# A change to a kernel

A Trainium2 kernel in raw Bass. Each change is traced through the code before it is run; then its result is given, and at the end why.

## The inputs

From the reference program:

~~~python
D_MODEL = 1024
BATCH = 1
SEQ = 256
DEPTH = 1
CHUNK = 64
N_META = 16
Q_BLOCK = 128
HEAD_DIM = 64
ROPE_DIM = HEAD_DIM // 4
ROPE_THETA = 500000.0
SB_HEADS = 8
DSA_HEADS = 8
KV_LATENT = 128
NOPE_DIM = HEAD_DIM - ROPE_DIM
IDX_HEADS = 8
IDX_DIM = 64
TOPK_MAX = 256
N_GROUPS = 4
EXP_PER_GROUP = 8
N_EXPERTS = N_GROUPS * EXP_PER_GROUP
TOP_E = 2
D_EXPERT = 512
EXPERT_BLOCK = 128
NORM_EPS = 1e-6
SB_W = SB_HEADS * HEAD_DIM
DSA_W = DSA_HEADS * HEAD_DIM
SPLITS = (SB_W, SB_W, SB_W, DSA_W, KV_LATENT, ROPE_DIM, IDX_HEADS * IDX_DIM, IDX_DIM, IDX_HEADS, D_MODEL, D_MODEL)
IN_WIDTH = 3 * SB_W + DSA_W + KV_LATENT + ROPE_DIM + IDX_HEADS * IDX_DIM + IDX_DIM + IDX_HEADS + 2 * D_MODEL
DEPTH_2 = 2
PAD = Q_BLOCK - N_META
N_A_LAYERS = DEPTH_2 // 2
N_B_LAYERS = DEPTH_2 - N_A_LAYERS
RMS_EPS = 1e-6
GN_EPS = 1e-5
ROPE_THETA_2 = 10000.0
MASK_VALUE = -1e30
RET_HEADS = 4
RET_QK_DIM = D_MODEL // RET_HEADS
RET_V_DIM = 2 * D_MODEL // RET_HEADS
MLA_HEADS = 8
def setup_inputs(seed=0):
    out = dict(first_inputs(seed))
    for name, value in second_inputs(seed + 1).items():
        if name != "x":
            out[name + "_2"] = value
    return out
def setup_inputs(seed=0):
    import zlib
    import numpy as np
    out = dict(_drawn_inputs(seed))
    spreads = {}
    factors = {'norm_ffn_g': 2.832,
     'b_group': 8.0,
     'b_router': 6.598,
     'norm_mix_g_2': 4.588,
     'norm_ffn_g_2': 4.977,
     'ret_gn_g_2': 8.0,
     'mla_norm_kv_g_2': 8.0,
     'mla_kv_a_norm_g_2': 8.0,
     'mla_q_a_norm_g_2': 8.0,
     'final_g_2': 2.786}
    for name, (base, spread) in spreads.items():
        noise = np.random.default_rng([zlib.crc32(name.encode()), seed]).standard_normal(out[name].shape)
        drawn = base * np.exp(spread * noise) if base else spread * noise
        out[name] = __import__('jax').numpy.asarray(drawn.astype(out[name].dtype))
    for name, factor in factors.items():
        out[name] = (out[name] * factor).astype(out[name].dtype)
    return out
~~~

## The kernel

This version passes the check below. Parts that the changes do not touch are left out, as marked.

~~~python
from contextlib import ExitStack
import numpy as np
import concourse.bass as bass
from concourse import mybir
F32 = mybir.dt.float32
F32R = mybir.dt.float32r
I32 = mybir.dt.int32
ALU = mybir.AluOpType
ACT = mybir.ActivationFunctionType
AX = mybir.AxisListType
P = 128
D = 1024
META = 16
SEQ = 256
# ... lines 15 to 21 left out
NG, EPG = 4, 8
NE = NG * EPG
DE = 512
TOP_E = 2
WIN = 32
NT = SEQ // P
OVER = SEQ * TOP_E // WIN
ITEMS = NE + OVER
RH = 4
RV = 512
RET_FROM = (0, 80, 208)
DEC_AT = (0, 272, 464)
DECW = 528
FB = 22
EPS = 1e-6
GN_EPS = 1e-5
BIG = 1e30
KEY_TILES = [(0, 128), (128, 112), (240, 32)]
KEY_COLS = [(0, 128), (128, 128), (240, 32)]
QRY_TILES = [(16, 144), (144, 272)]
SB_COLS = [(0, 16, 256), (256, 128, 144), (400, 240, 32)]
SBW = 432
# ... lines 44 to 49 stand in the diff
          ("w_in_qi", 32), ("w_in_ga", 32), ("w_in_ga", 32), ("w_in_gb", 32), ("w_in_gb", 32),
          ("w_up_a", 32), ("w_up_b", 32), ("w_o", 32), ("w_o", 32)]
         + [("ret_qk", 32)] * 4 + [("ret_v", 32)] * 4 + [("ret_gate", 32)] * 4 + [("ret_o", 32)] * 4
         + [("up0", 32)] * 11 + [("down0", FB)] * 8
         + [("kv_c", 32), ("kr_qa", 32), ("qa_rest", 24), ("kv_a", 32), ("q_r", 24), ("q_a", 24),
            ("kv_b", 32), ("q_b", 24)] + [("mla_o", 32)] * 2
         + [("up1", 32)] * 11 + [("down1", FB)] * 8)
FIRST_SLAB = {}
for _n, (_name, _b) in enumerate(SLABS):
    FIRST_SLAB.setdefault(_name, _n)
N_FIRST = FIRST_SLAB["ret_qk"]
MLA_STEPS = [(h, t) for h in range(HEADS) for t in range(2)]
MLA_KEYS = [144, T]
MLA_FILL = {0: ("qn2",), 1: ("qn3",), 2: ("kn4", "kn5"), 3: ("kn6", "kn7"), 4: ("vb0",), 5: ("qn4",), 6: ("vb1",),
# ... lines 64 to 71 left out
UNITS += [("za", 8, 1, "dve"), ("zb", 8, 1, "dve"), ("wo", 8, 2, "dve"),
          ("utok", 4, 0, "act"), ("accum", 4, 0, "dve"), ("even", 1, 0, "dve"),
          ("rqk", 16, 4, "dve"), ("rv", 12, 4, "act"), ("gate", 16, 4, "dve"), ("ro", 16, 0, "act"),
# ... lines 75 to 83 left out
UNIT0 = {}
# ... lines 85 to 88 left out
    UNIT0[_name] = len(FREED)
# ... lines 90 to 103 left out
def program(nc, a, out):
    base0 = 16512
    top = 229368
    def place(name, shape, offset, dt=F32):
        return nc.alloc_sbuf_tensor_at(name, [P] + shape, dt, offset=offset)
# ... lines 109 to 112 left out
    XPT = [place(f"expert_w{i}", [4096], base0 + 16384 * i) for i in range(6)]
    at = base0 + 114688
    fixed = {}
    for name, shape in [("H", [KB, T]), ("ident", [P]), ("ones", [P]), ("rot", [P]), ("cosw", [T]), ("sinw", [T]), ("gains", [N_GAINS]), ("rs", [T])]:
        fixed[name] = place(name, shape, at)
        at += -(-4 * int(np.prod(shape)) // 32) * 32
    H, ident, ones, rot, cosw, sinw, gains, rs = fixed.values()
    BND_AT = base0 + 114688 + 4 * (KB * T + 3 * P)
    SCORE_AT = at - 4 * T
    R0 = at
# ... lines 123 to 128 left out
    def region(name, shape, off, dt=F32):
        assert R0 + off + 4 * int(np.prod(shape)) <= top, (name, R0 + off + 4 * int(np.prod(shape)) - top)
        return place(name, shape, R0 + off, dt)
    XPT += [region("expert_w6", [4096], 0), place("expert_w7", [4096], base0 + 98304),
# ... lines 133 to 175 left out
    ZH = region("ZH", [KB, T], 0, F32R)
    ZL = region("ZL", [KB, T], 8 * B, F32R)
    ZT = region("ZT", [4, T], 17408)
    UM = region("UM", [KB, T], 43392)
    UTOK = region("UTOK", [NT, D], 35200)
    XW = region("XW", [KB, 2 * WIN], 72064)
    PERM = region("PERM", [NT, 2 * WIN], 17280)
    GT = [region(f"GT{i}", [SEQ], 17792 + 1024 * i) for i in range(2)]
    SG = [region(f"SG{i}", [P], 19840 + 512 * i) for i in range(2)]
    HID = [region(f"HID{i}", [P], 20864 + 512 * i) for i in range(2)]
    GT2 = [region(f"GT2{i}", [SEQ], 33152 + 1024 * i) for i in range(2)]
    HT = [region(f"HT{i}", [P], 21888 + 512 * i) for i in range(2)]
    YS = [region(f"YS{i}", [2 * P], 22912 + 1024 * i) for i in range(2)]
    ROWS = region("ROWS", [4, SEQ], 24960)
# ... lines 190 to 202 stand in the diff
    small["WRT"] = region("WRT", [KB, 36], 55680 + 12288 + 8 * WIN)
    utri = small["utri"]
    TBL = region("TBL", [ITEMS + 2], ro, I32)
    ro += -(-4 * (ITEMS + 2) // 32) * 32
    UMT = region("UMT", [KB, T], 55680)
    UMA = region("UMA", [T], 64384)
    RQ = region("RQ", [8, T], 17408)
    RK = region("RK", [8, T], 26112)
    RVV = [region(f"RV{h}", [3, RV], 34816 + 6144 * h) for h in range(RH)]
    GATE = region("GATE", [16, T], 59392)
    DEC = [region(f"DEC{i}", [DECW], 76800 + 4 * DECW * i) for i in range(3)]
    R1 = region("R1", [2, T], 76800)
    R2 = region("R2", [2, T], 78976)
    GSIG = [region(f"GSIG{i}", [T], 81152 + B * i) for i in range(2)]
# ... lines 217 to 262 left out
    NEG2 = region("NEG2", [sum(MLA_KEYS)], 74304)
# ... lines 264 to 267 left out
    with ExitStack() as ctx:
# ... lines 269 to 276 left out
        lo_done = sem("lo_done")
        unit_done = sem("unit_done")
        freed = {"act": sem("freed_act"), "dve": sem("freed_dve")}
        act_step, dve_step, pool_step = sem("act_step"), sem("dve_step"), sem("pool_step")
        const_in, norm_in, h_in, h_in2, sb_in, bnd_in, dsa_in, moe_in, tab2_in, meta2_in, mla_in = (
            sem(x) for x in ("const_in", "norm_in", "h_in", "h_in2", "sb_in", "bnd_in", "dsa_in", "moe_in", "tab2_in", "meta2_in", "mla_in"))
# ... lines 283 to 297 left out
        xp_full = [sem(f"xp_full{i}") for i in range(9)]
# ... lines 299 to 314 left out
        hi_piece, lo_piece = sem("hi_piece"), sem("lo_piece")
# ... lines 316 to 339 left out
        def _(sp):
            def load(dst, src, s):
                sp.dma_start(dst, src).then_inc(s, 16)
            def slab(n):
                if n >= 3:
                    sp.wait_ge(lo_done, n - 2)
                if FIRST_SLAB["ret_v"] <= n - 3 < FIRST_SLAB["ret_gate"]:
                    sp.wait_ge(unit_done, UNIT0["rv"] + 3 * (n - 3 - FIRST_SLAB["ret_v"]) + 1)
# ... lines 348 to 351 left out
            first_part = lambda t, us, half: t.rearrange("p (u h c) -> p u h c", u=4, h=2)[:, us, half, :]
            first_load = lambda us, half, s: load(first_part(RAW[0][:], us, half),
                                                  first_part(a["w_in_qa"][0], us, half), s)
# ... lines 355 to 373 left out
            sp.wait_ge(lo_done, 10)
            load(ADM[:], a["adm"], dsa_in)
            load(WUV[:], a["w_uv"], dsa_in)
            load(WUK[:], a["w_uk"], dsa_in)
            sp.wait_ge(rot_done, 10)
            load(BND[:], a["bound"], bnd_in)
            sp.wait_ge(sb_yd, PAIRS)
            slab(11)
            sp.wait_ge(kv_mm, 7)
            sp.wait_ge(ix_neg, 2)
            slab(12)
            sp.wait_ge(yb_mm, 4)
            slab(13)
            def expert(e, s):
                load(XPT[3 * s][:], a["w13"][e, 0], xp_full[3 * s])
                load(XPT[3 * s + 1][:], a["w13"][e, 1], xp_full[3 * s + 1])
# ... lines 390 to 406 stand in the diff
            load(XPT[7][:], a["w13"][2, 1], xp_full[7])
# ... lines 408 to 418 stand in the diff
                sp.wait_ge(xy_done, e - 2)
                load(XPT[3 * x + 2][:], a["w2"][e], xp_full[3 * x + 2])
            sp.wait_ge(tbl_done, 1)
            items = sp.value_load(TBL[0:1, ITEMS:ITEMS + 1], min_val=NE // 2, max_val=ITEMS // 2) * 2
            with sp.Fori(8, items, 2) as i:
                for s in range(2):
                    x = 1 - s
                    e = sp.value_load(TBL[0:1, bass.ds(i + s, 1)], min_val=0, max_val=NE - 1)
                    sp.wait_ge(xh_done, i + (s - 1))
                    expert(e, x)
                    sp.wait_ge(xy_done, i + (s - 1))
                    load(XPT[3 * x + 2][:], a["w2"][e], xp_full[3 * x + 2])
            for q in range(4):
                c = slice(1024 * q, 1024 * q + 1024)
# ... lines 433 to 436 left out
            sp.wait_ge(xh_done, items)
            slab(N_FIRST + 1)
            sp.wait_ge(moe_hidden, 1)
# ... lines 440 to 443 left out
            sp.wait_ge(rqk_done, 8)
# ... lines 445 to 449 left out
            sp.wait_ge(gate_t, 16)
            decay(2)
            sp.wait_ge(st_done, 3)
# ... lines 453 to 460 left out
            for half in range(2):
                k = slice(4 * half, 4 * half + 4)
                sp.wait_ge(out_done[half], 4)
                load(out[:, k, :], OUT[:, k, META:], stored)
            sp.wait_ge(stored, 32)
        @block.tensor
        def _(pe):
# ... lines 468 to 471 left out
            def product(g, n, at_, nk, xh, xl, ready={}, c0=0, bank=None):
# ... lines 473 to 482 left out
                mm.then_inc(unit_done, 1)
            def slab_ready(n):
                pe.wait_ge(lo_done, n + 1)
            def token_major(g, n, nk, width, col, xh, xl, t0):
# ... lines 487 to 492 left out
                mm.then_inc(unit_done, 1)
            def token_tail(g, n):
# ... lines 495 to 499 left out
                mm.then_inc(unit_done, 1)
# ... lines 501 to 509 left out
            def products_as_split(g, count, n, nk, xh, xl, parts, c0=0, before=lambda k: None):
# ... lines 511 to 514 left out
                for k, u in order:
# ... lines 516 to 526 left out
                    if k == nk - 1:
                        mm.then_inc(unit_done, 1)
# ... lines 529 to 549 left out
            for half in range(2):
                for u in range(4):
                    if half == 0 and u < 3:
                        pe.wait_ge(lo_first, u + 1)
                    elif half == 1 and u == 0:
                        pe.wait_ge(lo_first, 4)
                    elif half == 1 and u == 2:
                        slab_ready(0)
                    for k in range(4 * half, 4 * half + 4):
# ... lines 559 to 565 left out
                    if half == 1:
                        mm.then_inc(unit_done, 1)
# ... lines 568 to 623 left out
            def sb_later(p):
                pe.wait_ge(sb_sp, p + 1)
                for s in range(2):
                    x, spl = sbank(2 * (p % 2) + s), SB_L[p % 2][:, s, :]
                    pe.matmul(x[:, 0:SBW], negu[:], spl, start=False, stop=False, skip_group_check=True)
                    for j, (c, q, w) in enumerate(SB_COLS):
                        for jj in range(j + 1, 3):
                            c2, q2, w2 = SB_COLS[jj]
                            mm = pe.matmul(x[:, c + q2 - q:c + q2 - q + w2], negones[:], spl[:, c2:c2 + w2],
# ... lines 633 to 751 left out
            def gated_unit(m):
# ... lines 753 to 763 left out
                mm.then_inc(unit_done, 1)
# ... lines 765 to 772 left out
                    gated_unit(i // 2 - 1)
                else:
                    pe.wait_ge(sb_yd, PAIRS)
                    keep_busy(turn_bank(0), 3)
                if i % 4 == 2 and i >= 6:
                    dsa_weighted(i // 4 - 1)
                dsa_turned(i)
                dsa_turned(i + 1)
            dsa_weighted(3)
            gated_unit(7)
            attn[0] += len(DSA_STEPS)
            slab_ready(11)
            products_as_split(UNIT0["zb"], 2, 11, 4, lambda k: YBH[:, k, :], lambda k: YBL[:, k, :], None, META,
                              lambda k: pe.wait_ge(yb_done, k + 1))
            for m in range(2, 8):
# ... lines 788 to 794 stand in the diff
                for t in range(NT):
                    mm = pe.matmul(sbank(1)[:, 36 * t:36 * t + 36], UM[:, k, META + P * t:META + P * t + P],
                                   small["WRT"][:, k, :], start=(k == 0 and t == 0), stop=(k == KB - 1),
                                   skip_group_check=True)
                summed[0] += 1
                if k < KB - 1:
                    return
                pe.wait_ge(sq_first, KB - 1 + KB - 2)
                for t in range(NT):
                    pe.matmul(sbank(1)[:, 72 + t:73 + t], UMA[:, META + P * t:META + P * t + P],
                              ones[:, 0:1], start=False, stop=False, skip_group_check=True)
                pe.wait_ge(sq_done, summed[0])
                for t in range(NT):
                    mm = pe.matmul(sbank(1)[:, 72 + t:73 + t], UMT[:, k, META + P * t:META + P * t + P],
                                   ones[:, 0:1], start=False, stop=True, skip_group_check=True)
# ... lines 810 to 813 left out
            for n in (12, 13):
                if n == 12:
                    slab_ready(n)
                for u in range(4):
                    m = 4 * (n - 12) + u
                    if 4 <= m < 7:
                        pe.wait_ge(lo_piece, 9 + u + 1)
                    elif m == 7:
                        slab_ready(n)
                    if m == 0:
                        products_as_split(UNIT0["wo"], 2, n, KB, lambda k: ZH[:, k, :], lambda k: ZL[:, k, :], None, META,
                                          summed_gates)
                    elif m > 1:
                        product(UNIT0["wo"] + m, n, 8 * u, KB, lambda k: ZH[:, k, :], lambda k: ZL[:, k, :], c0=META)
# ... lines 828 to 834 left out
            for t in range(NT):
                q0 = META + P * t
                for half in range(2):
                    g = UNIT0["utok"] + 2 * t + half
                    bank_free(g)
                    for k in range(4):
                        mm = turn(gbank(g)[:, k * P:(k + 1) * P], UM[:, 4 * half + k, q0:q0 + P], P, P, k == 0)
                    mm.then_inc(unit_done, 1)
            MM, CC, CB, TA = (small[x] for x in ("MM", "CC", "CB", "TA"))
# ... lines 844 to 848 left out
            for t in range(NT):
                mm = pe.matmul(sbank(2)[0:NE, 0:1], MM[:, t, :], ones[:, 0:1], start=(t == 0), stop=(t == NT - 1))
            mm.then_inc(rank_done, 1)
            keep_busy(sbank(0), 2)
            for t in range(NT):
                c = slice(NE * t, NE * t + NE)
# ... lines 855 to 857 left out
                mm = pe.matmul(sbank(3)[:, c], utri[:], MM[:, t, :], start=(t == 0), stop=True,
# ... lines 859 to 861 left out
            pe.matmul(sbank(1)[:, 0:NE], CB[0:NE, :], utri[0:NE, 0:NE], start=True, stop=True,
                      skip_group_check=True)
            pe.matmul(sbank(1)[0:NE, NE:NE + 1], utri[0:NE, 0:NE], CC[0:NE, 1:2], start=False, stop=False,
                      skip_group_check=True)
            pe.matmul(sbank(1)[0:NE, NE:NE + 1], ident[0:NE, 0:NE], CC[0:NE, 1:2], start=False, stop=True,
                      skip_group_check=True).then_inc(rank_done, 1)
            def dispatch(first=False):
                for k in range(KB):
# ... lines 870 to 872 left out
                    for t in range(NT):
                        mm = pe.matmul(bank[:, 2 * WIN * k:2 * WIN * (k + 1)], UTOK[:, t, k * P:(k + 1) * P],
                                       PERM[:, t, :], start=(k in ((0, 4) if first else (0,)) and t == 0),
                                       stop=(t == NT - 1), skip_group_check=True)
                mm.then_inc(xd_done, 2)
            pe.wait_ge(freed["act"], FREED[UNIT0["utok"] + 3][1])
            keep_busy(sbank(0), 7)
            pe.wait_ge(perm_done, 2)
            pe.wait_ge(rank_free, 1)
            dispatch(True)
            pe.wait_ge(rt_m, 3)
            pe.matmul(sbank(2)[0:1, 0:OVER + 1], ones[0:NE, 0:1], TA[0:NE, 0:OVER + 1], start=True, stop=True)\
                .then_inc(rank_done, 1)
            def rows():
                pe.wait_ge(diag_done, NT)
                for t in range(NT):
                    pe.matmul(sbank(3 - 3 * t)[:, 0:4 * P], ones[:], DIAG[:, t, :, :], start=True, stop=True)\
                        .then_inc(rows_done, 1)
            def buffers(i, s):
# ... lines 892 to 904 stand in the diff
                                           XW[:, 4 * half + k, WIN * s:WIN * s + WIN],
                                           XPT[3 * x + half][:, (4 * k + j) * 2 * P:(4 * k + j + 1) * 2 * P],
                                           start=(half == 0 and k == 0), stop=(half == 1 and k == 3),
                                           skip_group_check=True)
                    if first and half == 0:
                        mm.then_inc(xh_half, 1)
                mm.then_inc(xh_done, 1)
            def turned(i, s):
                pe.wait_ge(xhid_done, i + (s + 1))
                pe.matmul(PS[:, 5 + s, 2 * P:3 * P], HID[s][:], ident[:], start=True, stop=True,
                          skip_group_check=True).then_inc(xtr_done, 1)
            def outputs(i, s):
# ... lines 917 to 923 stand in the diff
                                       XPT[3 * x + 2][:, (4 * c + j) * 2 * P:(4 * c + j + 1) * 2 * P],
                                       start=(c == 0), stop=(c == 3), skip_group_check=True)
                mm.then_inc(xy_done, 1)
            def combine(i, s, first=False):
                pe.wait_ge(xye_done, i + (s + 3))
                pe.wait_ge(gt_done, i + (s + 1))
                for b in range(2):
                    for j in range(4):
                        r = slice(WIN * j, WIN * j + WIN)
                        mm = pe.matmul(gbank(j)[:, SEQ * b:SEQ * b + SEQ], YS[s][r, P * b:P * b + P], GT[s][r, :],
                                       start=(first and b == 0), stop=True, skip_group_check=True)
                mm.then_inc(xc_done, 1)
            pe.wait_ge(xw_half, 1)
            hidden(0, 0, True)
            pe.wait_ge(tbl_done, 1)
            last = pe.value_load(TBL[0:1, ITEMS + 1:ITEMS + 2], min_val=NE - 2, max_val=ITEMS - 2)
# ... lines 940 to 950 left out
            pe.nop().then_inc(unit_done, 5)
# ... lines 952 to 981 left out
            def first_units(us, k):
# ... lines 983 to 985 left out
                for u in us:
# ... lines 987 to 990 left out
                    if k == KB - 1:
                        mm.then_inc(unit_done, 1)
# ... lines 993 to 1000 left out
            for k in range(KB):
                if k % 4 == 0:
                    pe.wait_ge(lo_piece, 13 + k // 4)
# ... lines 1004 to 1006 left out
            pe.wait_ge(lo_piece, 15)
# ... lines 1008 to 1011 left out
            for h in range(1, RH):
                if h > 1:
                    slab_ready(n + h)
                for u in range(4):
                    if h == 1 and u < 3:
                        pe.wait_ge(lo_piece, 15 + u + 1)
# ... lines 1018 to 1054 left out
            def ret_out(k0, k1):
# ... lines 1056 to 1060 left out
                for k in range(k0, k1):
# ... lines 1062 to 1066 left out
                    for u in range(2):
# ... lines 1068 to 1072 left out
                        if k == 15:
                            mm.then_inc(unit_done, 1)
            def ret_values(h, units=range(4)):
                pe.wait_ge(st_done, 3 * (h + 1))
                for v in units:
                    g = UNIT0["ro"] + 4 * h + v
# ... lines 1079 to 1083 left out
                    mm.then_inc(unit_done, 1)
# ... lines 1085 to 1220 left out
            def mla_weighted(h):
# ... lines 1222 to 1234 left out
                pe.matmul(o[:, P:2 * P], VM[0:32, 2, c], pt[0:32, 4 * P:5 * P], start=False, stop=True,
                          skip_group_check=True).then_inc(unit_done, 1)
            def out_part(u, k0, k1):
# ... lines 1238 to 1247 left out
                if k1 == KB:
                    mm.then_inc(unit_done, 1)
# ... lines 1250 to 1282 left out
        def _(act):
# ... lines 1284 to 1288 left out
            def loads(n):
                alone = n % 3 == 0 or (n % 3 == N_FIRST % 3 and n > N_FIRST)
                return 16 * (n // 3 + (0 if alone else 1))
            def hi(n):
                act.wait_ge(raw_full[n % 3], loads(n))
                if n >= 2:
                    act.wait_ge(unit_done, SLAB_UNITS[n - 2])
                w = SLABS[n][1] * P
                act.activation(WH[n % 2][:, 0:w], raw(n)[:, 0:w], ACT.Copy).then_inc(hi_done, 1)
            def read_out(g, dst, func=ACT.Copy, rows=slice(0, P), cols=slice(0, T), bank=None, **kw):
                act.wait_ge(unit_done, g + 1)
# ... lines 1300 to 1302 left out
            def hi_part(n, q):
                if n == N_FIRST:
                    act.wait_ge(raw_first[q], 16 * 2)
                elif q == 0:
                    act.wait_ge(raw_full[n % 3], loads(n))
                    act.wait_ge(unit_done, SLAB_UNITS[n - 2])
# ... lines 1309 to 1340 left out
            first_part = lambda t, us, half: t[:].rearrange("p (u h c) -> p u h c", u=4, h=2)[:, us, half, :]
            def first_hi(us, half):
                return act.activation(first_part(WH[0], us, half), first_part(RAW[0], us, half), ACT.Copy)
# ... lines 1344 to 1362 left out
            act.wait_ge(raw_full[1], loads(1))
# ... lines 1364 to 1409 left out
            act.wait_ge(lo_done, 9)
# ... lines 1411 to 1475 left out
            act.wait_ge(lo_done, 11)
# ... lines 1477 to 1516 left out
            act.activation(small["ROOT"][:], ones[:, 0:1], ACT.Sqrt)
            for m in range(KB):
                square_of_sum(UMT, "wo", m, META)
            norms[0] += 1
            act.wait_ge(ssq_done, norms[0])
            root_mean(small["RSC"][:], sbank(1)[:, 72:72 + NT], D, "eps").then_inc(std_done, 1)
            act.wait_ge(rt_gd, 1)
            for t in range(NT):
                for half in range(2):
                    c = slice(512 * half, 512 * half + 512)
                    read_out(UNIT0["utok"] + 2 * t + half, UTOK[:, t, c], cols=slice(0, 512),
                             scale=small["RSC"][:, t:t + 1])
            for j, tile in enumerate(("GE", "M2")):
                act.wait_ge(rt_exp, j + 1)
                act.activation(small[tile][:], small[tile][:], ACT.Exp).then_inc(rt_gd, 1)
# ... lines 1532 to 1555 left out
            last = act.value_load(TBL[0:1, ITEMS + 1:ITEMS + 2], min_val=NE - 2, max_val=ITEMS - 2)
# ... lines 1557 to 1628 left out
            def ret_read(h):
                if h >= 2:
                    act.wait_ge(gr_done, h - 1)
                for v in range(4):
                    g = UNIT0["ro"] + 4 * h + v
                    if h >= 2:
                        act.wait_ge(rlo_done, 4 * (h - 2) + v + 1)
                    act.wait_ge(unit_done, g + 1)
# ... lines 1637 to 1685 left out
            def latent(g, k, hi_tile, gain, c):
                act.wait_ge(unit_done, g + 1)
# ... lines 1688 to 1708 left out
            def values(g, j, c):
                if j < 2:
                    read_out(g, VM[:, j, c], cols=slice(0, 512), scale=RCOL[:, j:j + 1])
                else:
                    read_out(g, VM[0:32, j, c], rows=slice(96, P), cols=slice(0, 512), scale=RCOL[96:P, j:j + 1])
            for j in range(3):
                values(UNIT0["va_m"] + j, j, slice(0, 512))
# ... lines 1716 to 1726 left out
            for i, (h, t) in enumerate(MLA_STEPS):
# ... lines 1728 to 1730 left out
                if t == 0 and h >= 2:
                    act.wait_ge(unit_done, UNIT0[f"om{h - 2}"] + 1)
# ... lines 1733 to 1740 left out
                for name in MLA_FILL.get(i, ()):
                    if name[:2] == "vb":
                        values(UNIT0[name], int(name[2:]), slice(512, 1024))
# ... lines 1744 to 1766 left out
        def _(dve):
# ... lines 1768 to 1772 left out
            def lo(n):
                dve.wait_ge(hi_done, n + 1)
                w = SLABS[n][1] * P
                dve.tensor_tensor(wl_of(n)[:, 0:w], raw(n)[:, 0:w], WH[n % 2][:, 0:w].bitcast(F32),
                                  ALU.subtract).then_inc(lo_done, 1)
            pieces = [0]
            def lo_part(n, q):
                if q < 3:
                    pieces[0] += 1
                    dve.wait_ge(hi_piece, pieces[0])
# ... lines 1783 to 1787 left out
                ins.then_inc(lo_done if q == 3 else lo_piece, 1)
# ... lines 1789 to 1796 left out
            def add_to_h(g, m, c0=0):
                dve.wait_ge(unit_done, g + 1)
                freeing(dve.tensor_tensor(H[:, m, c0:], gbank(g)[:, c0:T], H[:, m, c0:], ALU.add))
            def bc(ap, shape):
                return ap.broadcast_to(shape)
# ... lines 1802 to 1809 left out
            def lo_of_first(n, q):
# ... lines 1811 to 1815 left out
                dve.tensor_tensor(WL[n][:, c], RAW[n][:, c], WH[n][:, c].bitcast(F32),
                                  ALU.subtract).then_inc(lo_first if q < 3 else lo_done, 1)
# ... lines 1818 to 1820 left out
            first_part = lambda t, us, half: t[:].rearrange("p (u h c) -> p u h c", u=4, h=2)[:, us, half, :]
            def first_lo(us, half):
                return dve.tensor_tensor(first_part(WL[0], us, half), first_part(RAW[0], us, half),
                                         first_part(WH[0], us, half).bitcast(F32), ALU.subtract)
# ... lines 1825 to 1836 left out
            first_lo(slice(2, 4), 1).then_inc(lo_done, 1)
# ... lines 1838 to 1928 left out
            dve.wait_ge(unit_done, SLAB_UNITS[9])
            key_mask(0)
            attn = [0]
            def split_out(g, rows, dh, dl, n=T):
                dve.wait_ge(unit_done, g + 1)
# ... lines 1934 to 1954 left out
            def gated_out(m):
                dve.wait_ge(unit_done, UNIT0["za"] + m + 1)
# ... lines 1957 to 1980 left out
            for m in range(8):
                g = UNIT0["zb"] + m
                dve.wait_ge(unit_done, g + 1)
# ... lines 1984 to 1986 left out
                    dve.wait_ge(z_lo, m - 3)
                freeing(dve.tensor_tensor(ZT[:, m % 4, META:], gbank(g)[:, META:T], GB[:, m, META:], ALU.mult))
                dve.wait_ge(freed["dve"], FREED[g][1])
                dve.tensor_tensor(ZT[:, m % 4, META:], ZT[:, m % 4, META:], GA[:, m, META:], ALU.add).then_inc(z_done, 1)
                if m < 4:
                    lo_part(12, m)
            lo_part(13, 0)
            for m in range(8):
                add_to_h(UNIT0["wo"] + m, m, META)
                c = GAINS["ffn"] + m
                dve.wait_ge(freed["dve"], FREED[UNIT0["wo"] + m][1])
                dve.tensor_scalar(UM[:, m, META:], H[:, m, META:], gains[:, c:c + 1], None, ALU.mult).then_inc(nrm_done, 1)
                if m < 3:
                    lo_part(13, m + 1)
# ... lines 2001 to 2007 stand in the diff
            for t in range(NT):
                ins = dve.scalar_tensor_tensor(out=LG[:, t, :], in0=sbank(1)[:, 36 * t:36 * t + 36], scalar=RSC[:, t:t + 1],
                                               in1=q["RB"][:], op0=ALU.mult, op1=ALU.add)
            link(ins)
            lg, le = LG[:, :, 0:NG], LG[:, :, NG:NG + NE]
            def first_max(dst, src, n, desc, top_):
                tmp = q["GTMP"] if n == NG else q["ET"]
                link(dve.tensor_reduce(top_[:], src, AX.X, ALU.max))
                link(dve.tensor_tensor(tmp[:], src, bc(top_[:].unsqueeze(2), [P, NT, n]), ALU.is_ge))
                link(dve.tensor_tensor(tmp[:], tmp[:], bc(desc.unsqueeze(1), [P, NT, n]), ALU.mult))
                link(dve.tensor_reduce(q["TM"][:], tmp[:], AX.X, ALU.max))
                link(dve.tensor_tensor(dst[:], bc(desc.unsqueeze(1), [P, NT, n]),
                                       bc(q["TM"][:].unsqueeze(2), [P, NT, n]), ALU.is_equal))
            first_max(q["OG"], lg, NG, q["DESC"][:, 0:NG], q["GM"])
            dve.tensor_tensor(q["GE"][:], lg, bc(q["GM"][:].unsqueeze(2), [P, NT, NG]), ALU.subtract)\
                .then_inc(rt_exp, 1)
            link(dve.tensor_scalar(q["OG"][:], q["OG"][:], -1.0, BIG, ALU.add, ALU.mult))
            for t in range(NT):
                ins = dve.tensor_tensor(q["EM"][:, t, :].rearrange("p (g e) -> p g e", g=NG),
                                        le[:, t, :].rearrange("p (g e) -> p g e", g=NG),
                                        bc(q["OG"][:, t, :].unsqueeze(2), [P, NG, EPG]), ALU.add)
            link(ins)
            first_max(q["O1"], q["EM"][:], NE, q["DESC"][:, NG:NG + NE], q["M1"])
# ... lines 2031 to 2033 left out
            first_max(q["O2"], q["EM"][:], NE, q["DESC"][:, NG:NG + NE], q["M2"])
            dve.tensor_tensor(q["MM"][:], q["O1"][:], q["O2"][:], ALU.add).then_inc(rt_m, 1)
            dve.tensor_tensor(q["M2"][:], q["M2"][:], q["M1"][:], ALU.subtract).then_inc(rt_exp, 1)
            CC, TA, TF, IO = q["CC"], q["TA"], q["TF"], q["IOTA"]
            DST, GATES, EBASE, CODE = q["DST"], q["GATES"], q["EBASE"], q["CODE"]
            e = slice(0, NE)
            dve.wait_ge(rank_done, 1)
            link(dve.tensor_copy(CC[e, 0:1], sbank(2)[e, 0:1]))
            link(dve.tensor_scalar(q["N7"][e, :], q["THR"][e, :], CC[e, 0:1], None, ALU.is_lt))
# ... lines 2043 to 2045 left out
            rank = sbank(3)[:, 0:NT * NE].rearrange("p (t e) -> p t e", t=NT)
            CHO, OVR, BASE = q["CHO"], q["OVR"], q["BASE"]
            dve.wait_ge(rank_done, 2)
            dve.tensor_tensor(CODE[:], rank, bc(EBASE[:, 0, :].unsqueeze(1), [P, NT, NE]), ALU.add)
# ... lines 2050 to 2059 left out
            link(dve.tensor_tensor(q["BK"][:], sbank(1)[:, 0:NE], EBASE[:, 1, :], ALU.add))
            for c in range(2):
                ins = dve.tensor_tensor(OVR[:, c], OVR[:, c], bc(q["BK"][:].unsqueeze(1), [P, NT, NE]), ALU.mult)
# ... lines 2063 to 2065 left out
            def window(pair):
                for t in range(NT):
                    dve.tensor_scalar(PERM[:, t, :], IO[:], DST[:, 0, t:t + 1], None, ALU.is_equal)\
                        .then_inc(perm_half, 1)
                for t in range(NT):
# ... lines 2071 to 2075 left out
            link(dve.tensor_copy(CC[e, 2:3], sbank(1)[e, NE:NE + 1]))
            link(dve.tensor_scalar(TA[e, 0:OVER], IO[e, 0:OVER], CC[e, 2:3], None, ALU.is_ge))
            dve.tensor_copy(TA[e, OVER:OVER + 1], CC[e, 1:2]).then_inc(rt_m, 1)
            dve.wait_ge(rt_gd, 3)
            link(dve.tensor_reduce(q["PG"][:], q["GE"][:], AX.X, ALU.add))
# ... lines 2081 to 2084 left out
            for t in range(NT):
# ... lines 2086 to 2089 left out
            dve.wait_ge(diag_done, NT)
# ... lines 2091 to 2093 left out
            link(dve.tensor_copy(TF[0:1, 0:NE], IO[0:1, 0:NE]))
            link(dve.tensor_scalar(TF[0:1, NE:ITEMS], sbank(2)[0:1, 0:OVER], float(NE - 1), None, ALU.min))
            link(dve.tensor_copy(CC[0:1, 6:7], sbank(2)[0:1, OVER:OVER + 1]))
            link(dve.tensor_scalar(TA[0:1, 0:OVER // 2], IO[0:1, 0:OVER:2], CC[0:1, 6:7], None, ALU.is_lt))
            link(dve.tensor_reduce(TF[0:1, ITEMS:ITEMS + 1], TA[0:1, 0:OVER // 2], AX.X, ALU.add))
            link(dve.tensor_scalar(TF[0:1, ITEMS:ITEMS + 1], TF[0:1, ITEMS:ITEMS + 1], float(NE // 2), None, ALU.add))
            link(dve.tensor_scalar(TF[0:1, ITEMS + 1:ITEMS + 2], TF[0:1, ITEMS:ITEMS + 1], 2.0, -2.0, ALU.mult, ALU.add))
            dve.tensor_copy(TBL[0:1, :], TF[0:1, :]).then_inc(tbl_done, 1)
# ... lines 2102 to 2104 left out
            def weights(i, s):
                dve.wait_ge(xc_done, i + (s + 1))
                dve.wait_ge(slot_done, i + (s + 1))
                dve.scalar_tensor_tensor(out=GT[s][:], in0=ROWS[:, 0, :], scalar=q["SLOT"][:, 0:1],
                                         in1=ROWS[:, 2, :], op0=ALU.is_equal, op1=ALU.mult).then_inc(gt_half, 1)
                dve.scalar_tensor_tensor(out=GT2[s][:], in0=ROWS[:, 1, :], scalar=q["SLOT"][:, 0:1],
                                         in1=ROWS[:, 3, :], op0=ALU.is_equal, op1=ALU.mult).then_inc(gt_half, 1)
                dve.wait_ge(gt_half, i * 2 + (2 * s + 2))
                dve.tensor_scalar(q["SLOT"][:], q["SLOT"][:], float(WIN), None, ALU.add).then_inc(slot_done, 1)
# ... lines 2114 to 2119 left out
            last = dve.value_load(TBL[0:1, ITEMS + 1:ITEMS + 2], min_val=NE - 2, max_val=ITEMS - 2)
# ... lines 2121 to 2128 left out
            for t in range(NT):
# ... lines 2130 to 2132 left out
            dve.wait_ge(rows_read, NT)
# ... lines 2134 to 2182 left out
            for h in range(RH):
                for p in range(2):
                    g = UNIT0["rqk"] + 4 * h + 2 * p
                    b = g % 4
                    dve.wait_ge(unit_done, g + 2)
# ... lines 2188 to 2216 left out
            def weigh(h):
                dve.wait_ge(dec_in[h % 3], 16 * (h // 3 + 1))
                if h >= 2:
                    dve.wait_ge(unit_done, UNIT0["ro"] + 4 * (h - 1))
# ... lines 2221 to 2227 left out
            for s in range(4):
                for u in range(4):
                    j = 4 * s + u
                    g = UNIT0["gate"] + j
                    dve.wait_ge(unit_done, g + 1)
# ... lines 2233 to 2244 left out
            for h in range(RH):
# ... lines 2246 to 2250 left out
                dve.wait_ge(freed["act"], FREED[UNIT0["ro"] + 4 * h + 3][1])
# ... lines 2252 to 2275 left out
            def ffn(layer, c0=0):
# ... lines 2277 to 2280 left out
                for p in range(FB):
                    g = UNIT0[f"up{layer}"] + 2 * p
                    ft, fu = FT[p % 2][:, c0:], FU[p % 2][:, c0:]
                    dve.wait_ge(unit_done, g + 1)
# ... lines 2285 to 2287 left out
                    dve.wait_ge(unit_done, g + 2)
# ... lines 2289 to 2293 left out
            def scaled_sum(layer, s, c0=0):
                g = UNIT0[f"down{layer}"] + s
                dve.wait_ge(unit_done, g + 1)
# ... lines 2297 to 2322 left out
            dve.wait_ge(unit_done, UNIT0["krq"] + 1)
# ... lines 2324 to 2335 left out
            def scaled_out(g, dst, t, c):
                dve.wait_ge(unit_done, g + 1)
# ... lines 2338 to 2416 left out
        def _(pool):
# ... lines 2418 to 2461 left out
            pool.tensor_tensor(XM[:], H[:, :, 0:META], gains[:, c2:c2 + KB].unsqueeze(2).broadcast_to([P, KB, META]),
# ... lines 2463 to 2486 left out
            pool.tensor_tensor(XT[:], H[:, :, 240:272], GFG[:].unsqueeze(2).broadcast_to([P, KB, 32]), ALU.mult)\
                .then_inc(xt_done, 1)
            accumulate(NACC1, lambda m: SQ3[:, m, :], 8, None, META)
            for h in range(RH):
# ... lines 2491 to 2494 left out
                pool.tensor_copy(RKE[h % 2][:].rearrange("p b (j c) -> p b j c", j=4),
                                 RK[:, 2 * h:2 * h + 2, 240:272].unsqueeze(2).broadcast_to([P, 2, 4, 32]))\
# ... lines 2497 to 2528 left out
def constants():
    f4 = np.float32
# ... lines 2531 to 2536 left out
    c["c_negu"] = np.where(i >= j, -1.0, 0.0).astype(f4)
    c["c_negones"] = -np.ones((P, P), f4)
    c["m_utri"] = (i < j).astype(f4)
    def swap(period, half):
        r = np.zeros((P, P), f4)
        for m in range(P):
            w = m % period
            if w < half:
                r[m + half, m] = -1.0
            elif w < 2 * half:
                r[m - half, m] = 1.0
        return r
    def angles(inv, rows):
        ang = pos.astype(f4)[None, :] * inv.astype(f4)[np.maximum(rows, 0)][:, None]
        cos = np.where(rows[:, None] >= 0, np.cos(ang.astype(np.float64)), 1.0).astype(f4)
        sin = np.where(rows[:, None] >= 0, np.sin(ang.astype(np.float64)), 0.0).astype(f4)
# ... lines 2553 to 2569 left out
    c["bound"] = np.where(adm > 0, 3e38, -3e38).astype(f4)
    late = chunk[META:].reshape(2, P)
    c["neg"] = np.concatenate([np.where(chunk[None, 0:n] <= late[t][:, None], 0.0, -BIG)
                               for t, n in enumerate(MLA_KEYS)], axis=1).astype(f4)
# ... lines 2574 to 2582 left out
    c["m_IOTA"] = np.broadcast_to(np.arange(2 * WIN, dtype=f4), (P, 2 * WIN)).copy()
    c["m_THR"] = np.broadcast_to(WIN * np.arange(1, 8, dtype=f4), (P, 7)).copy()
    first = WIN * np.arange(NE, dtype=f4)
    c["m_EBASE"] = np.broadcast_to(np.stack([first, WIN * (NE - 1) - first]), (P, 2, NE)).copy()
    c["m_SLOT"] = (np.arange(P) % WIN).astype(f4)[:, None]
    c["m_DESC"] = np.broadcast_to(np.concatenate([np.arange(NG, 0, -1), np.arange(NE, 0, -1)]).astype(f4),
                                  (P, NG + NE)).copy()
    return c
def units(w):
    k, m = w.shape
    return w.reshape(k // P, P, m // P, P).transpose(1, 2, 0, 3)
def cut(w, n):
    p, u = w.shape[:2]
    return w.reshape(p, n, u // n, -1).transpose(1, 0, 2, 3).reshape(n, p, -1)
def layout(x):
    np_ = {k: np.asarray(v) for k, v in x.items()}
    d = {}
    fm = lambda t: np.ascontiguousarray(t.T.reshape(KB, P, -1).transpose(1, 0, 2))
    d["h_first"] = fm(np.concatenate([np_["meta_tokens"], np_["x"][0]], axis=0))
    d["meta2"] = fm(np_["meta_2"])
    col = lambda g: g.reshape(-1, P).T
    d["gains"] = np.concatenate([col(g) for g in (
        np_["norm_mix_g"][0], np_["norm_ffn_g"][0], np_["norm_final_g"], np_["norm_mix_g_2"][0],
        np_["norm_ffn_g_2"][0], np_["mla_norm_kv_g_2"], np_["norm_mix_g_2"][1], np_["mla_kv_a_norm_g_2"],
        np_["mla_q_a_norm_g_2"][0], np_["norm_ffn_g_2"][1], np_["final_g_2"], np_["ret_gn_g_2"][0])]
        + [np.full((P, 1), eps, np.float32) for eps in (EPS, EPS * EPS, GN_EPS * RV * RV)], axis=1)
    w = np_["w_in"][0]
    parts = np.split(w, np.cumsum([512, 512, 512, 512, LAT, 16, 512, HD, HEADS, D, D])[:-1], axis=1)
    qa, ka, va, qb, ckv, kr, qi, ki, wi, ga, gb = parts
    zeros = lambda n: np.zeros((D, n), w.dtype)
    slab_kmajor = lambda v: v.reshape(-1, P, v.shape[1]).transpose(1, 0, 2).reshape(1, P, -1)
    d["w_in_qa"], d["w_in_ka"] = cut(units(qa), 1), cut(units(ka), 1)
    d["w_in_va"] = slab_kmajor(va)
    d["w_in_qb"], d["w_in_qi"] = cut(units(qb), 1), cut(units(qi), 1)
    misc = np.concatenate([ckv, kr, zeros(48), kr, zeros(48), ki, ki, wi, zeros(P - HEADS)], axis=1)
    d["w_in_misc"] = cut(units(misc), 1)
    d["w_in_ga"], d["w_in_gb"] = cut(units(ga), 2), cut(units(gb), 2)
    d["w_up_a"], d["w_up_b"] = cut(units(np_["w_up_a"][0]), 1), cut(units(np_["w_up_b"][0]), 1)
    d["w_o"] = cut(units(np_["w_o"][0]), 2)
# ... lines 2622 to 2628 stand in the diff
    d["w13"] = np.stack(up, axis=5).transpose(0, 1, 3, 2, 4, 5, 6).reshape(NE, 2, P, 4096)
    d["w2"] = np_["w2"][0].reshape(NE, 4, P, D).transpose(0, 2, 1, 3).reshape(NE, P, 4096)
    w = np_["ret_w_in_2"][0]
    q, k = w[:, 0:D].reshape(D, RH, 256), w[:, D:2 * D].reshape(D, RH, 256)
    d["ret_qk"] = cut(units(np.concatenate([q, k], axis=2).reshape(D, 2 * D)), 4)
    pieces = d["ret_qk"][0].reshape(P, 2, 2, 2, 4, P)
    d["ret_qk"][0] = np.ascontiguousarray(pieces.transpose(0, 1, 3, 2, 4, 5)).reshape(d["ret_qk"][0].shape)
    d["ret_v"] = np.concatenate([slab_kmajor(w[:, 2 * D + RV * h:2 * D + RV * (h + 1)]) for h in range(RH)])
    d["ret_gate"] = cut(units(w[:, 4 * D:6 * D]), 4)
    d["ret_o"] = cut(units(np_["ret_w_o_2"][0]), 4)
    for layer in range(2):
        w1, w3 = units(np_["ffn_w1_2"][layer]), units(np_["ffn_w3_2"][layer])
        d[f"up{layer}"] = cut(np.stack([w1, w3], axis=2).reshape(P, 2 * FB, KB, P), 11)
        d[f"down{layer}"] = cut(units(np_["ffn_w2_2"][layer]), 8)
    w = np_["mla_w_kv_a_2"]
    d["kv_c"] = cut(units(w[:, 0:512]), 1)
    qa = np_["mla_w_q_a_2"][0]
    d["kr_qa"] = cut(units(np.concatenate([w[:, 512:], w[:, 512:], qa[:, 0:3 * P]], axis=1)), 1)
    d["qa_rest"] = cut(units(qa[:, 3 * P:]), 1)
    w = np_["mla_w_kv_b_2"].reshape(512, HEADS, 2 * P)
    for name, at in (("kv_a", 0), ("kv_b", 4)):
        k, v = w[:, at:at + 4, 0:P].reshape(512, 512), w[:, at:at + 4, P:].reshape(512, 512)
        d[name] = np.concatenate([cut(units(k), 1), slab_kmajor(v)], axis=2)
    w = np_["mla_w_q_b_2"][0].reshape(768, HEADS, P + HD)
    d["q_r"] = cut(units(w[:, :, P:].reshape(768, 512)), 1)
# ... lines 2654 to 2659 stand in the diff
    from concourse.bass_utils import run_bass_kernel_spmd
    arrays = layout(inputs)
    nc = bacc.Bacc("TRN2", target_bir_lowering=False, num_devices=1)
    a = {k: nc.dram_tensor("in_" + k, v.shape, mybir.dt.from_np(v.dtype), kind="ExternalInput").ap()
         for k, v in arrays.items()}
    out = nc.dram_tensor("out_0", (P, KB, SEQ), F32, kind="ExternalOutput").ap()
    program(nc, a, out)
    r = run_bass_kernel_spmd(nc, [{"in_" + k: v for k, v in arrays.items()}], core_ids=[0])
    y = r.results[0]["out_0"]
    return y.transpose(2, 1, 0).reshape(1, SEQ, D)
~~~

## The check

Each version is built for the chip and then run in the instruction-level simulator with its race detector on. The run must end, and the outputs must be finite and agree with the reference within bounds. A version can fail by a data race, a semaphore race, a deadlock, NaN or inf, wrong values, a read of memory that it has not written, or a refusal by the build. The simulator fills memory that was never written with NaN and refuses most reads of bytes that still belong to an earlier tile. The race detector takes semaphore waits and drains, with what follows from them, as order. Queue order serves between TensorE's matmuls and transposes, except in the row-tile case below; on another engine it does not order a compute instruction's write after an earlier compute instruction's read, whatever the distance. It also counts as data races, when nothing orders them, two engines on one PSUM bank and 32-partition quadrant, reads included; two matmuls from different row tiles of one tiling mode into one bank and quadrant; and two Pool instructions in which different Q7 cores both read or both write the same 16 partitions, the cores being counted from each operand's start partition. A wait on an engine's compute instruction covers its earlier compute instructions. Most reads of SBUF or PSUM bytes last written under another tensor's name are refused, padding included.

## Change 1, to the kernel above

~~~diff
--- before.py
+++ after.py
@@ -44,6 +44,9 @@
 PAIRS = HEADS // 2
 DSA_STEPS = [(2 * p + s, t) for p in range(4) for t in range(2) for s in range(2)]
 DSA_PIECES = {3: 0, 6: 1, 9: 2, 12: 3}
+TABLES = [("RB", [36]), ("DESC", [36]), ("utri", [P]), ("THR", [7]), ("EBASE", [2, NE]), ("SLOT", [1])]
+TAB_WIDTH = {name: -(-int(np.prod(shape)) // 8) * 8 for name, shape in TABLES}
+TAB_COLS = sum(TAB_WIDTH.values())
 DSA_LATER = {6: 0, 8: 1, 12: 2, 14: 3}
 DSA_KEYS = [(0, 128), (144, 128), (128, 16)]
 SLABS = ([("w_in_qa", 32), ("w_in_ka", 32), ("w_in_va", 32), ("w_in_qb", 32), ("w_in_misc", 32),
@@ -190,13 +193,20 @@
     DIAG = region("DIAG", [NT, 4, P], 29056)
     ro = 76160
     small = {}
-    for name, shape in [("LG", [NT, 36]), ("RB", [36]), ("DESC", [36]), ("utri", [P]),
-                        ("THR", [7]), ("GM", [NT]), ("GE", [NT, 4]), ("OG", [NT, 4]), ("GTMP", [NT, 4]),
+    TABS = region("TABS", [TAB_COLS], ro)
+    at = 0
+    for name, shape in TABLES:
+        n = int(np.prod(shape))
+        small[name] = TABS[:, at:at + n]
+        at += TAB_WIDTH[name]
+    small["EBASE"] = small["EBASE"].rearrange("p (t e) -> p t e", t=2)
+    ro += 4 * TAB_COLS
+    for name, shape in [("LG", [NT, 36]), ("GM", [NT]), ("GE", [NT, 4]), ("OG", [NT, 4]), ("GTMP", [NT, 4]),
                         ("PG", [NT]), ("EM", [NT, 32]), ("O1", [NT, 32]), ("O2", [NT, 32]), ("ET", [NT, 32]),
                         ("M1", [NT]), ("M2", [NT]), ("TM", [NT]), ("MM", [NT, 32]), ("CODE", [NT, 32]),
                         ("BK", [32]), ("CHO", [2, NT, 32]), ("OVR", [2, NT, 32]),
                         ("BASE", [2, NT]), ("DST", [2, NT]), ("GATES", [2, NT]), ("CC", [8]), ("CB", [P]), ("N7", [7]),
-                        ("TA", [OVER + 1]), ("TF", [ITEMS + 2]), ("EBASE", [2, NE]), ("SLOT", [1]), ("RSC", [NT]), ("ROOT", [1])]:
+                        ("TA", [OVER + 1]), ("TF", [ITEMS + 2]), ("RSC", [NT]), ("ROOT", [1])]:
         small[name] = region(name, shape, ro)
         ro += -(-4 * int(np.prod(shape)) // 32) * 32
     small["IOTA"] = region("IOTA", [2 * WIN], 75168)
@@ -390,17 +400,25 @@
             sp.wait_ge(lo_done, 12)
             load(XPT[2][:], a["w2"][1], xp_full[2])
             sp.wait_ge(unit_done, UNIT0["wo"])
-            for name in ("RB", "DESC", "utri", "THR", "IOTA", "WRT", "EBASE", "SLOT"):
-                load(small[name][:], a["m_" + name], moe_in)
+            load(small["WRT"][:], a["m_WRT"], moe_in)
+            load(TABS[:], a["m_TABS"], moe_in)
+            load(small["IOTA"][:], a["m_IOTA"], moe_in)
             sp.wait_ge(lo_done, 13)
             load(XPT[0][:], a["w13"][1, 0], xp_full[0])
-            sp.wait_ge(lo_done, 14)
-            load(XPT[1][:], a["w13"][1, 1], xp_full[1])
+            for q in range(4):
+                c = slice(1024 * q, 1024 * q + 1024)
+                if q < 3:
+                    sp.wait_ge(lo_piece, 9 + q + 1)
+                else:
+                    sp.wait_ge(lo_done, 14)
+                load(XPT[1][:, c], a["w13"][1, 1][:, c], xp_full[1])
             sp.wait_ge(unit_done, UNIT0["wo"] + 4)
             load(XPT[3][:], a["w13"][0, 0], xp_full[3])
             load(XPT[5][:], a["w2"][0], xp_full[5])
-            sp.wait_ge(unit_done, UNIT0["wo"] + 8)
-            load(XPT[4][:], a["w13"][0, 1], xp_full[4])
+            for q in range(4):
+                c = slice(1024 * q, 1024 * q + 1024)
+                sp.wait_ge(unit_done, UNIT0["wo"] + 4 + q + 1)
+                load(XPT[4][:, c], a["w13"][0, 1][:, c], xp_full[4])
             sp.wait_ge(nrm_done, 8)
             load(H[:, :, 0:META], a["meta2"], meta2_in)
             load(XPT[6][:], a["w13"][2, 0], xp_full[6])
@@ -408,11 +426,15 @@
             sp.wait_ge(ssq_done, 2)
             load(XPT[8][:], a["w2"][2], xp_full[8])
             sp.wait_ge(xh_half, 1)
-            load(XPT[3][:], a["w13"][3, 0], xp_full[3])
+            for half in range(2):
+                c = slice(2048 * half, 2048 * half + 2048)
+                load(XPT[3][:, c], a["w13"][3, 0][:, c], xp_full[3])
             sp.wait_ge(xh_done, 1)
             load(XPT[4][:], a["w13"][3, 1], xp_full[4])
             sp.wait_ge(xy_done, 1)
-            load(XPT[5][:], a["w2"][3], xp_full[5])
+            for half in range(2):
+                c = slice(2048 * half, 2048 * half + 2048)
+                load(XPT[5][:, c], a["w2"][3][:, c], xp_full[5])
             for e, x in ((4, 0), (5, 2), (6, 1), (7, 0)):
                 sp.wait_ge(xh_done, e - 2)
                 expert(e, x)
@@ -788,7 +810,7 @@
                 product(UNIT0["zb"] + m, 11, 4 * m, 4, lambda k: YBH[:, k, :], lambda k: YBL[:, k, :], c0=META)
             def routed(k):
                 if k == 0:
-                    pe.wait_ge(moe_in, 16 * 8)
+                    pe.wait_ge(moe_in, 16 * 3)
                 if k == KB - 1:
                     keep_busy(sbank(0), 2)
                 pe.wait_ge(nrm_done, k + 1)
@@ -892,13 +914,18 @@
                 if isinstance(i, int) and i + s < 6:
                     return ((1, 16), (0, 16), (2, 16), (1, 32), (0, 32), (2, 32))[i + s]
                 return 1 - s, i * 8
+            def pieces(i, s, part):
+                x, loads = buffers(i, s)
+                if part == 1:
+                    return loads + (48 if x < 2 else 0)
+                return loads + (16 if x == 1 and (not isinstance(i, int) or i + s > 0) else 0)
             def hidden(i, s, first=False):
                 x, loads = buffers(i, s)
                 pe.wait_ge(xht_done, i + (s + 1))
                 for half in range(2):
                     if first and half == 1:
                         pe.wait_ge(xw_done, 2)
-                    pe.wait_ge(xp_full[3 * x + half], loads)
+                    pe.wait_ge(xp_full[3 * x + half], pieces(i, s, half))
                     for k in range(4):
                         for j in range(4):
                             mm = pe.matmul(PS[32 * j:32 * j + 32, 5 + s, 0:2 * P],
@@ -917,7 +944,7 @@
                 pe.wait_ge(xht_done, i + (s + 3))
                 pe.wait_ge(xye_done, i + (s + 2))
                 x, loads = buffers(i, s)
-                pe.wait_ge(xp_full[3 * x + 2], loads)
+                pe.wait_ge(xp_full[3 * x + 2], pieces(i, s, 2))
                 for c in range(4):
                     for j in range(4):
                         mm = pe.matmul(PS[32 * j:32 * j + 32, 7, 0:2 * P], HT[s][:, WIN * c:WIN * c + WIN],
@@ -2001,7 +2028,7 @@
             q = small
             LG, RSC = q["LG"], q["RSC"]
             norms[0] += 1
-            dve.wait_ge(moe_in, 16 * 8)
+            dve.wait_ge(moe_in, 16 * 3)
             dve.wait_ge(std_done, norms[0])
             dve.reciprocal(RSC[:], RSC[:]).then_inc(rt_gd, 1)
             dve.wait_ge(rt_gd, 1)
@@ -2622,7 +2649,7 @@
     uk = np_["w_uk"][0].transpose(1, 0, 2)
     d["w_uk"] = np.concatenate([np.zeros((LAT, HEADS, 16), uk.dtype), uk], axis=2).reshape(LAT, 4, P)
     d["w_uv"] = np_["w_uv"][0].transpose(1, 0, 2).reshape(LAT, HEADS * HD)
-    d["m_RB"] = np.broadcast_to(np.concatenate([np_["b_group"][0], np_["b_router"][0]]), (P, NG + NE))
+    rb = np.broadcast_to(np.concatenate([np_["b_group"][0], np_["b_router"][0]]), (P, NG + NE))
     d["m_WRT"] = np.concatenate([np_["w_group"][0], np_["w_router"][0]], axis=1)\
         .reshape(KB, P, NG + NE).transpose(1, 0, 2)
     up = [np_[k][0].reshape(NE, 2, 4, P, 4, P) for k in ("w1", "w3")]
@@ -2654,6 +2681,9 @@
     d["q_a"], d["q_b"] = (cut(units(w[:, at:at + 4, 0:P].reshape(768, 512)), 1) for at in (0, 4))
     d["mla_o"] = cut(units(np_["mla_w_o_2"][0]), 2)
     d.update(constants())
+    tabs = {"RB": rb, **{name: d.pop("m_" + name) for name, shape in TABLES if name != "RB"}}
+    d["m_TABS"] = np.concatenate([np.pad(tabs[name].reshape(P, -1), ((0, 0), (0, TAB_WIDTH[name] - int(np.prod(shape)))))
+                                  for name, shape in TABLES], axis=1).astype(np.float32)
     return {k: np.ascontiguousarray(v) for k, v in d.items()}
 def kernel(**inputs):
     import concourse.bacc as bacc
~~~

### Trace

1. Hunks in order.
- `TABLES`, `TAB_WIDTH`, `TAB_COLS`: module constants.
- SBUF: one `TABS` region at `ro = 76160`; RB, DESC, utri, THR, EBASE and SLOT become views of it, and most of the other small tensors move. `at` is reused as a column counter.
- SP: three `moe_in` loads replace eight; XPT[1] and XPT[4] are loaded in quarters.
- SP: the second loads of XPT[3] and XPT[5] are loaded in halves.
- PE: `routed` waits `16 * 3`; new `pieces` supplies the `xp_full` waits in `hidden` and `outputs`.
- DVE: `moe_in` waits `16 * 3`.
- Host: `rb` and the other tables are packed into `m_TABS`.

2. Table widths in floats: RB 40, DESC 40, utri 128, THR 8, EBASE 64, SLOT 8, which sum to 288, or 1152 bytes. TABS covers 76160..77312. Before, LG held 76160..76448 and RB, DESC, utri, THR held 76448..77312. LG is now at 77312..77600, and GM through TF move up by 288 bytes. The removed EBASE (256) and SLOT (32) took 288 bytes near the end, so RSC, ROOT and TBL keep their addresses. The total does not grow.

3. Do DMAs now land earlier on live bytes? The early-written bytes that are new are 76160..76448, where LG was written only after `std_done`. The load waits for `unit_done >= UNIT0["wo"]`, when DVE can still be reading GA and GB for m = 7. Their placement is left out. RB already landed at 76448 and IOTA at 75168..75424 at that point. With T = 272 a row is 1088 bytes and 76160 = 70 * 1088, so a feature-major tenant plausibly ends there; XW ends at 74112 and WRT lies at 68224..69376. The printed lines show no tenant in the 288 bytes, but they cannot exclude one. The shifted scratch tensors end in bytes that EBASE and SLOT already received at this early time.

4. Does reusing `at` move anything? `R0 = at`, `SCORE_AT` and `BND_AT` are evaluated earlier as values, and `region` uses `R0`. Printed later placements use `region`. This raises nothing.

5. Are the views usable? `q["RB"][:]` is [P,36]; DESC slices 0:4 and 4:36 fit 36; `utri[0:NE, 0:NE]` slices a [P,128] view; `q["THR"][e, :]` has 7 columns. EBASE is 64 contiguous columns rearranged to [P,2,32], so `EBASE[:, 0, :]` works. SLOT is [P,1]. Every offset is a multiple of 32 bytes, and the matmul operands start at partition 0 as before. All are written by the single TABS DMA under that tensor's name, padding included. SLOT is updated in place by DVE in its own bytes.

6. Host data: RB is (P,36), padded by 4; DESC likewise; THR 7 to 8; EBASE reshapes (P,2,32) to 64; SLOT 1 to 8. Concatenation follows the `TABLES` order that the views use. `d.pop` comes after `d.update(constants())`, and `m_DESC`, `m_utri`, `m_THR`, `m_EBASE`, `m_SLOT` exist there or among its lines. `m_IOTA` and `m_WRT` stay. `rb` is not reassigned in the printed lines.

7. `moe_in`: WRT, TABS and IOTA give 48 = `16 * 3`, the full sum, so neither waiter can pass with a load outstanding. No other printed waiter uses 128. The loads precede the new waits on SP, so `routed(0)` does not depend on them.

8. XPT[1] quarters. It starts 16384 bytes in, where by the old waits slab 13's raw data lies (`n % 3 == 1`). Old guard: `lo_done, 14`. New guards: `lo_piece` 10, 11, 12, then `lo_done` 14. Do they name slab 13's parts? DVE calls `lo_part(13, 0)` after `lo_part(12, 0..3)`, and PE waits `lo_piece, 9 + u + 1` for m = 4 + u, so 10 is part 0. Lo parts 0 to 2 follow ACT's hi parts through `hi_piece`. Exact column slices of the parts are left out, but PE unit u reads `8 * u` blocks of 128, that is columns 1024u..1024u+1024, after the matching piece, so part q must supply at least that quarter. A 4096-column slab in four parts gives 1024 each. First quarter 0..1023 at value 10; third 2048..3071 at 12; last at `lo_done` 14. The overwritten quarter has had its last reader.

9. XPT[4] quarters hold slab 13's hi weights. Guards are `UNIT0["wo"] + 5, 6, 7, 8`. Unit m = 4 + q increments last after reading `8 * q` blocks; TensorE matmuls complete in program order by the Trainium skill's TensorE page, so value wo+5 means m = 4 finished reading 0..1023, and wo+8 covers the last quarter. Is DVE still reading the same hi quarter? PE itself waited for `lo_piece` 10..12, or `slab_ready(13)` for m = 7, so that read precedes the unit's increment. No race follows.

10. Can SP stall in a cycle? It waits for pieces 10..12 and slab 13. DVE makes piece 10 before any `add_to_h` of wo and the rest after `add_to_h` of wo 0, 1 and 2 in turn, whose PE units need slab 12 and not any later SP load. Slab 13 was loaded earlier. SP then waits for wo+4..wo+8, also free of the expert loads. It drains.

11. `xp_full` counts.
- Buffer 3: e0 gives 16; e3 in halves gives 48; e6 64; e8 80. `pieces(.., 0)` gives 16, 32+16, 48+16, 64+16.
- Buffer 4: e0 64; e3 80; e6 96; e8 112. `loads + 48` gives 64, 80, 96, 112.
- Buffer 5: 16, 48, 64, 80; part 2 gives the same.
- Buffer 1: e1 64; e4 80; e7 96; e9 112, matching.
- Buffers 0 and 2: 16, 32, 48, 64, matching plain `loads`.
- Buffers 6 to 8: x = 2 adds nothing; 16 then 32.
For a runtime `i`, x = 1 at s = 0 takes `i * 8 + 16`, and the last trip keeps the same constant because one load per slot per trip adds 16. The expression form matches `i * 2 + (2 * s + 2)` used elsewhere.

12. The skill's DMA page warns about two DMAs in flight sharing a semaphore. Here every wait is the complete sum of issued loads, and no intermediate value is waited for. Could the next expert's load fill a count? e3's halves of XPT[3] follow `xh_half`, which PE raises after its wait for 16; the XPT[5] halves follow `xy_done` 1; e4's load of XPT[1] follows `xh_done` 2, past the wait for 64. No count is ambiguous.

13. Halves of XPT[3]: `xh_half` increments after all of half 0's matmuls, which read every column of XPT[3], so both halves are safe. `c` slices 0..2047 and 2048..4095 cover the tile. The name `pieces` in PE's function is separate from DVE's `pieces = [0]`; a hidden PE use is not shown.

14. Weighing: counts, widths and guards agree on every traced trip. The riskiest new access is the quarter overwrite of XPT[4], closed by `mm.then_inc(unit_done, 1)` together with `pe.wait_ge(lo_piece, 9 + u + 1)`. What remains is the unseen tenant of 76160..76448 and possible hidden `moe_in` waits. The forecast is a pass.

Verdict before the run: it passes the check (chance of passing: 83 in 100).

### Result

The version passed the check. It also gave the right result on a Trainium2 chip.

## Why change 1 passed

A near version read memory that it had not written, or went out of bounds:

~~~text
RuntimeError: Attempt to read data for sbuf tensor RB_150 (id: 107) accessed memory that's potentially conflicting with
  - TABS_149 (line 111, 
~~~

From that version to this one:

~~~diff
--- before.py
+++ after.py
@@ -195,5 +195,12 @@
     small = {}
     TABS = region("TABS", [TAB_COLS], ro)
-    for name, shape in [*TABLES, ("LG", [NT, 36]), ("GM", [NT]), ("GE", [NT, 4]), ("OG", [NT, 4]), ("GTMP", [NT, 4]),
+    at = 0
+    for name, shape in TABLES:
+        n = int(np.prod(shape))
+        small[name] = TABS[:, at:at + n]
+        at += TAB_WIDTH[name]
+    small["EBASE"] = small["EBASE"].rearrange("p (t e) -> p t e", t=2)
+    ro += 4 * TAB_COLS
+    for name, shape in [("LG", [NT, 36]), ("GM", [NT]), ("GE", [NT, 4]), ("OG", [NT, 4]), ("GTMP", [NT, 4]),
                         ("PG", [NT]), ("EM", [NT, 32]), ("O1", [NT, 32]), ("O2", [NT, 32]), ("ET", [NT, 32]),
                         ("M1", [NT]), ("M2", [NT]), ("TM", [NT]), ("MM", [NT, 32]), ("CODE", [NT, 32]),
~~~

The packed load could most easily break on names. One DMA, `load(TABS[:], a["m_TABS"], moe_in)`, now writes all six tables under the name TABS, and the readers still ask for `q["RB"]`, `utri` and the rest. The line `small[name] = TABS[:, at:at + n]` makes each of them a view of the same tensor, so every read falls on bytes last written under the name it uses.

The near version kept `*TABLES` in the loop that calls `region(name, shape, ro)`. RB therefore became a separate tensor at the same `ro` as TABS, which that version had not advanced. The message names exactly this pair: a read of `RB_150` over memory of `TABS_149`. The rule comes from the check: most reads of bytes last written under another tensor's name are refused.

The rest is counting. The padded widths are 40, 40, 128, 8, 64 and 8, which give 288 columns, and `ro += 4 * TAB_COLS` puts LG after them at 77312. `m_TABS` pads in the same order. Three loads give 48 on `moe_in`. For the split weights, `pieces` asks for each full sum: 48 on buffer 3 for expert 3, and 64 on buffers 1 and 4 at their first use.

The trace in hindsight. The forecast was right. Step 5 decided it: the six tables are views and "All are written by the single TABS DMA under that tensor's name, padding included", which is the point the near version broke. Steps 8, 9, 11 and 12 close the quarter overwrites and the `xp_full` sums; recounted, buffer 1 asks for 64, 80, 96, 112 and buffer 3 for 16, 48, 64, 80, as the loads supply. One clause is false: step 3 says that the printed lines show no tenant in the 288 bytes, but `GATE` at 59392 takes 16 rows of 1088 bytes and ends at 76800, so it covers them. It belongs to the later retention layer and covered LG's old bytes as well, so it does not meet the early load. Step 3 left any earlier tenant of 76160..76448 open, step 8 inferred the part slices from the product units, and step 13 left a hidden use of `pieces` open; all rested on left-out lines. The pass in the simulator and the right result on the chip show no fault from any of them.

To carry over. When several loads are packed into one, check that every reader's name is a view of the tensor that the load writes, not a second allocation over it. Then recount each wait against the new number of loads, buffer by buffer.
